# Starting the odd layer's first projections (gate logits and k0) at the end of the even layer, and reordering the y loads by token half

A Trainium2 kernel in Tile, reviewed for correctness before it was run.

## The reference

~~~python
import math
import jax
import jax.numpy as jnp
from jax import lax
import numpy as np
D_MODEL = 1024
BATCH = 1
SEQ = 1024
DEPTH = 2
N_EVEN = (DEPTH + 1) // 2
N_ODD = DEPTH // 2
RMS_EPS = 1e-6
A_WIDTH = D_MODEL
A_HEAD_DIM = 64
A_HEADS = A_WIDTH // A_HEAD_DIM
A_PATTERNS = ((128, 1), (512, 4), (2048, 16))
A_BLOCK = 128
B_WIDTH = D_MODEL
B_EXPAND = 128
B_HEADS = B_WIDTH // B_EXPAND
B_HEAD_DIM = B_WIDTH // B_HEADS
B_CHUNK = 64
EVEN_SIZES = (A_WIDTH, A_WIDTH, A_WIDTH, A_WIDTH, B_WIDTH, B_WIDTH, B_WIDTH, B_WIDTH)
EVEN_IN = sum(EVEN_SIZES)
EVEN_MIX = A_WIDTH + B_WIDTH
C_HEAD_K = 128
C_HEAD_V = 128
C_K_HEADS = D_MODEL // C_HEAD_K
C_V_HEADS = 2 * C_K_HEADS
C_KEY_WIDTH = C_K_HEADS * C_HEAD_K
C_VAL_WIDTH = C_V_HEADS * C_HEAD_V
C_CONV = 4
C_CHUNK = 64
C_CONV_CH = 2 * C_KEY_WIDTH + C_VAL_WIDTH
ODD_SIZES = (C_CONV_CH, C_VAL_WIDTH, C_V_HEADS, C_V_HEADS)
ODD_IN = sum(ODD_SIZES)
kernel_name = 'hybrid_dilated_hgrn2_gdn_trunk'
def _split(t, sizes):
    return jnp.split(t, np.cumsum(sizes)[:-1].tolist(), axis=-1)
def rms_norm(x, w):
    xf = x.astype(jnp.float32)
    y = xf * lax.rsqrt(jnp.mean(xf * xf, axis=-1, keepdims=True) + RMS_EPS)
    return (y * w.astype(jnp.float32)).astype(x.dtype)
def l2_normalize(x):
    return x * lax.rsqrt(jnp.sum(x * x, axis=-1, keepdims=True) + RMS_EPS)
def dilated_branch(q, k, v, window, dilation):
    bsz, s, h, dh = q.shape
    L = s // dilation
    nb = -(-L // A_BLOCK)
    Lp = nb * A_BLOCK
    steps = window // dilation
    def to_residue(t):
        t = t.reshape(bsz, L, dilation, h, dh).transpose(0, 2, 1, 3, 4)
        return jnp.pad(t, ((0, 0), (0, 0), (0, Lp - L), (0, 0), (0, 0)))
    def key_windows(t):
        t = jnp.pad(to_residue(t), ((0, 0), (0, 0), (A_BLOCK, 0), (0, 0), (0, 0)))
        t = t.reshape(bsz, dilation, nb + 1, A_BLOCK, h, dh)
        return jnp.concatenate([t[:, :, :-1], t[:, :, 1:]], axis=3)
    qr = to_residue(q).reshape(bsz, dilation, nb, A_BLOCK, h, dh)
    kw = key_windows(k)
    vw = key_windows(v)
    qpos = jnp.arange(nb)[:, None] * A_BLOCK + jnp.arange(A_BLOCK)[None, :]
    kpos = jnp.arange(nb)[:, None] * A_BLOCK - A_BLOCK + jnp.arange(2 * A_BLOCK)[None, :]
    dist = qpos[:, :, None] - kpos[:, None, :]
    valid = (dist >= 0) & (dist <= steps) & (kpos[:, None, :] >= 0)
    sc = jnp.einsum('brnqhd,brnkhd->brnhqk', qr, kw).astype(jnp.float32) * (A_HEAD_DIM ** -0.5)
    sc = jnp.where(valid[None, None, :, None], sc, -jnp.inf)
    m = jnp.max(sc, axis=-1, keepdims=True)
    p = jnp.exp(sc - m)
    den = jnp.sum(p, axis=-1, keepdims=True)
    o = jnp.einsum('brnhqk,brnkhd->brnqhd', p / den, vw.astype(jnp.float32))
    lse = jnp.swapaxes((m + jnp.log(den))[..., 0], -1, -2)
    def from_residue(t):
        t = t.reshape((bsz, dilation, Lp) + t.shape[4:])[:, :, :L]
        t = jnp.swapaxes(t, 1, 2)
        return t.reshape((bsz, s) + t.shape[3:])
    return from_residue(o), from_residue(lse)
def dilated_mixture_attention(q, k, v):
    outs, lses = [], []
    for window, dilation in A_PATTERNS:
        o, lse = dilated_branch(q, k, v, window, dilation)
        outs.append(o)
        lses.append(lse)
    wts = jax.nn.softmax(jnp.stack(lses), axis=0)
    return jnp.einsum('gbsh,gbshd->bshd', wts, jnp.stack(outs))
def hgrn2_chunked(q, f_logit, i, lb, norm_w):
    bsz, s, h, e = q.shape
    n = s // B_CHUNK
    q = q.astype(jnp.float32)
    i = i.astype(jnp.float32)
    lbh = lb.reshape(h, e)
    log_f = jnp.logaddexp(jnp.log(lbh), jnp.log1p(-lbh) + jax.nn.log_sigmoid(f_logit.astype(jnp.float32)))
    k = -jnp.expm1(log_f)
    def chunks(t):
        return t.reshape(bsz, n, B_CHUNK, h, t.shape[-1]).transpose(1, 0, 3, 2, 4)
    qc, kc, vc = chunks(q), chunks(k), chunks(i)
    gc = jnp.cumsum(chunks(log_f), axis=-2)
    causal = jnp.tril(jnp.ones((B_CHUNK, B_CHUNK), dtype=bool))
    def step(state, inp):
        qb, kb, vb, gb = inp
        o_inter = jnp.einsum('bhce,bhev->bhcv', qb * jnp.exp(gb), state)
        diff = gb[:, :, :, None, :] - gb[:, :, None, :, :]
        decay = jnp.exp(jnp.where(causal[:, :, None], diff, -jnp.inf))
        attn = jnp.einsum('bhie,bhje,bhije->bhij', qb, kb, decay)
        o = o_inter + jnp.einsum('bhij,bhjv->bhiv', attn, vb)
        g_last = gb[:, :, -1]
        k_tail = kb * jnp.exp(g_last[:, :, None, :] - gb)
        new_state = state * jnp.exp(g_last)[..., None] + jnp.einsum('bhce,bhcv->bhev', k_tail, vb)
        return new_state, o
    state0 = jnp.zeros((bsz, h, e, i.shape[-1]), jnp.float32)
    _, o = lax.scan(step, state0, (qc, kc, vc, gc))
    o = o.transpose(1, 0, 3, 2, 4).reshape(bsz, s, h, i.shape[-1])
    return rms_norm(o, norm_w)
def even_mixer(hn, w_in, w_out, lb, hgrn_norm_w):
    bsz, s, _ = hn.shape
    aq, ak, av, ag, bq, bf, bi, bg = _split(hn @ w_in, EVEN_SIZES)
    shp_a = (bsz, s, A_HEADS, A_HEAD_DIM)
    a_out = dilated_mixture_attention(aq.reshape(shp_a), ak.reshape(shp_a), av.reshape(shp_a))
    b_out = hgrn2_chunked(bq.reshape(bsz, s, B_HEADS, B_EXPAND), bf.reshape(bsz, s, B_HEADS, B_EXPAND),
                          bi.reshape(bsz, s, B_HEADS, B_HEAD_DIM), lb, hgrn_norm_w)
    mixed = jnp.concatenate([
        a_out.reshape(bsz, s, A_WIDTH).astype(hn.dtype) * jax.nn.silu(ag),
        b_out.reshape(bsz, s, B_WIDTH).astype(hn.dtype) * jax.nn.silu(bg)], axis=-1)
    return mixed @ w_out
def causal_depthwise_conv(x, w):
    return lax.conv_general_dilated(x, w[:, None, :].astype(x.dtype), window_strides=(1,),
                                    padding=[(w.shape[0] - 1, 0)],
                                    dimension_numbers=('NWC', 'WIO', 'NWC'),
                                    feature_group_count=x.shape[-1])
def gated_delta_rule_chunked(q, k, v, g, beta):
    bsz, s, h, dk = q.shape
    dv = v.shape[-1]
    n = s // C_CHUNK
    def chunks(t):
        return t.reshape(bsz, n, C_CHUNK, h, -1).transpose(0, 3, 1, 2, 4)
    qc, kc, vc = chunks(q), chunks(k), chunks(v)
    bc = chunks(beta[..., None])
    gcum = jnp.cumsum(chunks(g[..., None])[..., 0], axis=-1)
    causal = jnp.tril(jnp.ones((C_CHUNK, C_CHUNK), dtype=bool))
    strict = jnp.tril(jnp.ones((C_CHUNK, C_CHUNK), dtype=bool), -1)
    decay = jnp.exp(jnp.where(causal, gcum[..., :, None] - gcum[..., None, :], -jnp.inf))
    kb = kc * bc
    lower = jnp.where(strict, jnp.einsum('bhnid,bhnjd->bhnij', kb, kc) * decay, 0.0)
    a_mat = lower + jnp.eye(C_CHUNK, dtype=jnp.float32)
    rhs = jnp.concatenate([vc * bc, kb * jnp.exp(gcum)[..., None]], axis=-1)
    sol = lax.linalg.triangular_solve(a_mat, rhs, left_side=True, lower=True, unit_diagonal=True)
    u, w = sol[..., :dv], sol[..., dv:]
    attn_qk = jnp.einsum('bhnid,bhnjd->bhnij', qc, kc) * decay
    q_dec = qc * jnp.exp(gcum)[..., None]
    k_tail = kc * jnp.exp(gcum[..., -1:] - gcum)[..., None]
    g_last = jnp.exp(gcum[..., -1])
    def step(state, inp):
        u_n, w_n, a_n, qd_n, kt_n, gl_n = inp
        v_new = u_n - jnp.einsum('bhcd,bhdv->bhcv', w_n, state)
        o = jnp.einsum('bhcd,bhdv->bhcv', qd_n, state) + jnp.einsum('bhij,bhjv->bhiv', a_n, v_new)
        new_state = state * gl_n[..., None, None] + jnp.einsum('bhcd,bhcv->bhdv', kt_n, v_new)
        return new_state, o
    xs = tuple(jnp.moveaxis(t, 2, 0) for t in (u, w, attn_qk, q_dec, k_tail, g_last))
    state0 = jnp.zeros((bsz, h, dk, dv), jnp.float32)
    _, o = lax.scan(step, state0, xs)
    return o.transpose(1, 0, 3, 2, 4).reshape(bsz, s, h, dv)
def odd_mixer(hn, w_in, conv_w, dt_bias, a_log, norm_w, w_out):
    bsz, s, _ = hn.shape
    qkv, z, b_logit, a_logit = _split(hn @ w_in, ODD_SIZES)
    qkv = jax.nn.silu(causal_depthwise_conv(qkv, conv_w)).astype(jnp.float32)
    q, k, v = _split(qkv, (C_KEY_WIDTH, C_KEY_WIDTH, C_VAL_WIDTH))
    rep = C_V_HEADS // C_K_HEADS
    q = jnp.repeat(l2_normalize(q.reshape(bsz, s, C_K_HEADS, C_HEAD_K)), rep, axis=2) * (C_HEAD_K ** -0.5)
    k = jnp.repeat(l2_normalize(k.reshape(bsz, s, C_K_HEADS, C_HEAD_K)), rep, axis=2)
    v = v.reshape(bsz, s, C_V_HEADS, C_HEAD_V)
    beta = jax.nn.sigmoid(b_logit.astype(jnp.float32))
    g = -jnp.exp(a_log.astype(jnp.float32)) * jax.nn.softplus(a_logit.astype(jnp.float32) + dt_bias.astype(jnp.float32))
    o = gated_delta_rule_chunked(q, k, v, g, beta)
    o = rms_norm(o, norm_w) * jax.nn.silu(z.astype(jnp.float32).reshape(bsz, s, C_V_HEADS, C_HEAD_V))
    return o.reshape(bsz, s, C_VAL_WIDTH).astype(hn.dtype) @ w_out
def setup_inputs(seed: int = 0) -> dict:
    key = jax.random.key(seed)
    ks = jax.random.split(key, 16)
    f32 = jnp.float32
    nrm = lambda k, shp, sc: jax.random.normal(k, shp, f32) * sc
    dt = jnp.exp(jax.random.uniform(ks[10], (N_ODD, C_V_HEADS), f32, math.log(1e-3), math.log(1e-1)))
    return {
        'x': nrm(ks[0], (BATCH, SEQ, D_MODEL), 1.0),
        'norm_w': 1.0 + nrm(ks[1], (DEPTH, D_MODEL), 0.02),
        'final_norm_w': 1.0 + nrm(ks[2], (D_MODEL,), 0.02),
        'even_w_in': nrm(ks[3], (N_EVEN, D_MODEL, EVEN_IN), D_MODEL ** -0.5),
        'even_w_out': nrm(ks[4], (N_EVEN, EVEN_MIX, D_MODEL), EVEN_MIX ** -0.5),
        'hgrn_lb_logits': nrm(ks[5], (N_EVEN, B_HEADS * B_EXPAND), 0.1),
        'hgrn_norm_w': 1.0 + nrm(ks[6], (N_EVEN, B_HEAD_DIM), 0.02),
        'odd_w_in': nrm(ks[7], (N_ODD, D_MODEL, ODD_IN), D_MODEL ** -0.5),
        'odd_conv_w': nrm(ks[8], (N_ODD, C_CONV, C_CONV_CH), C_CONV ** -0.5),
        'odd_dt_bias': jnp.log(jnp.expm1(dt)),
        'odd_a_log': jnp.log(jax.random.uniform(ks[9], (N_ODD, C_V_HEADS), f32, 1.0, 16.0)),
        'odd_norm_w': 1.0 + nrm(ks[11], (N_ODD, C_HEAD_V), 0.02),
        'odd_w_out': nrm(ks[12], (N_ODD, C_VAL_WIDTH, D_MODEL), C_VAL_WIDTH ** -0.5),
    }
def reference(x, norm_w, final_norm_w, even_w_in, even_w_out, hgrn_lb_logits, hgrn_norm_w,
              odd_w_in, odd_conv_w, odd_dt_bias, odd_a_log, odd_norm_w, odd_w_out):
    lb_all = jnp.cumsum(jax.nn.softmax(hgrn_lb_logits.astype(jnp.float32), axis=0), axis=0)
    lb_all = jnp.maximum(lb_all - lb_all[0:1], 0.0)
    h = x
    for layer in range(DEPTH):
        hn = rms_norm(h, norm_w[layer])
        j = layer // 2
        if layer % 2 == 0:
            h = h + even_mixer(hn, even_w_in[j], even_w_out[j], lb_all[j], hgrn_norm_w[j])
        else:
            h = h + odd_mixer(hn, odd_w_in[j], odd_conv_w[j], odd_dt_bias[j], odd_a_log[j],
                              odd_norm_w[j], odd_w_out[j])
    return rms_norm(h, final_norm_w)
_drawn_inputs = setup_inputs
def setup_inputs(seed=0):
    import zlib
    import numpy as np
    out = dict(_drawn_inputs(seed))
    spreads = {}
    factors = {'final_norm_w': 2.783, 'hgrn_norm_w': 5.788, 'odd_norm_w': 5.654}
    for name, (base, spread) in spreads.items():
        noise = np.random.default_rng([zlib.crc32(name.encode()), seed]).standard_normal(out[name].shape)
        drawn = base * np.exp(spread * noise) if base else spread * noise
        out[name] = jnp.asarray(drawn.astype(out[name].dtype))
    for name, factor in factors.items():
        out[name] = (out[name] * factor).astype(out[name].dtype)
    return out
~~~

## The kernel before

This version passed the check below.

Parts that the change does not touch are left out, as marked.

~~~python
from contextlib import ExitStack
from itertools import chain
import numpy as np
import concourse.bass as bass
import concourse.tile as tile
from concourse import mybir
from concourse._compat import with_exitstack
F32 = mybir.dt.float32
F32R = mybir.dt.float32r
BF16 = mybir.dt.bfloat16
I32 = mybir.dt.int32
AF = mybir.ActivationFunctionType
ALU = mybir.AluOpType
PSUM = bass.MemoryType.PSUM
DRAM = bass.MemoryType.DRAM
P = 128
D = 1024
T = 1024
NT = T // P
KC = D // P
EPS = 1e-6
NW = 7
NFAR = 6
WG = 32 * NFAR + 256
C_ID = 0
C_G = C_ID + 128
C_TRI = C_G + WG
C_MA = C_TRI + 128
C_LV = C_MA + 128
C_ID32 = C_LV + 5 * 16
C_T0 = C_ID32 + 32
C_PM = C_T0 + 512
C_ALL = C_PM + 128
# ... lines 34 to 62 left out
class Plan:
    SEM = {"PE": 500, "DVE": 250, "ACT": 250, "POOL": 250, "SP": 250}
    OWN = 40
# ... lines 66 to 69 left out
    def add(self, key, f, name, a, kw):
        out = [z for z in (a[0], kw.get("accum_out")) if z is not None]
        ins = [z for z in (*a[1:], *kw.values()) if isinstance(z, bass.AP) and z is not kw.get("accum_out")]
        self.ops.append(dict(key=key, f=f, name=name, a=a, kw=kw, out=out, ins=ins, i=len(self.ops), want=len(self.ops) - self.lead))
    def early(self, lead, steps):
        while True:
            old, self.lead = self.lead, lead
# ... lines 77 to 182 left out
    def run(self):
# ... lines 184 to 223 left out
        while done_n < n:
            best = None
            for k in keys:
                if ready[k]:
                    s = max(free[k], min(at[i] for i in ready[k]))
                    if best is None or s < best[0]:
                        best = s, k
            if best is None:
                raise RuntimeError("the order of the tiles' places does not work out")
            s, k = best
            i = min((i for i in ready[k] if at[i] <= s), key=lambda i: ops[i]["want"])
            ready[k].remove(i)
            held, got = self.times(ops[i], last)
# ... lines 237 to 242 left out
    def give(self):
        order = sorted(range(len(self.ops)), key=lambda i: (self.starts[i], i))
        ops, self.ops = self.ops, None
        for i in order:
            ops[i]["f"](*ops[i]["a"], **ops[i]["kw"])
class Lane:
    def __init__(self, plan, key, engine):
        self.plan, self.key, self.engine = plan, key, engine
    def __getattr__(self, name):
        f = getattr(self.engine, name)
        def call(*a, **kw):
            if self.plan.ops is None:
                return f(*a, **kw)
            self.plan.add(self.key, f, name, a, kw)
        return call
@with_exitstack
def trunk_kernel(ctx: ExitStack, tc: tile.TileContext, x, ew, ewo, ow, owab, owo, nw, fnw, lbl, hnw,
# ... lines 260 to 264 left out
    cp = ctx.enter_context(tc.tile_pool(name="cp", bufs=1))
    wp = ctx.enter_context(tc.tile_pool(name="wp", bufs=3))
    hp = ctx.enter_context(tc.tile_pool(name="hp", bufs=1))
    dp = ctx.enter_context(tc.tile_pool(name="dp", bufs=1, space=DRAM))
    pp = ctx.enter_context(tc.tile_pool(name="pp", bufs=1, space=PSUM))
    BANKS = {"pj": 2, "a": 2, "b": 2, "c": 1, "d": 1}
    def bank(tag, shape, name):
        return pp.tile(shape, F32, name=name, tag=tag, bufs=BANKS[tag])
    ident = cp.tile([P, 128], F32, name="ident")
    epsc = cp.tile([P, 1], F32, name="epsc")
    dve.memset(epsc, EPS)
    def load_row(dst, row):
        sync.dma_start(dst, bass.AP(tensor=row.tensor, offset=row.offset, ap=[[0, P], [1, row.shape[-1]]]))
    queue = [(ew[i], 4) for i in (*range(16, 32), *range(16))] + [(ewo[g], 4) for g in range(8)] + [(owab, 0)]
    for i in (21, *sorted(range(24), key=lambda i: (i // 3, 1, i) if i % 3 < 2 else (i // 3 + 2, i == 2, i + 4.5 * (i == 2)))):
        queue += [(ow[i], 4)]
    queue += [(w, 4) for w in [owo[g] for g in range(8)]]
    queue = iter(enumerate(queue))
    def cut(src, hi, lo, name):
        raw = wp.tile([P, 512], F32, name=f"raw{name}", tag="raw", bufs=2)
        sync.dma_start(raw, src)
        act.copy(hi, raw)
        dve.tensor_tensor(lo, raw, hi.bitcast(F32), op=ALU.subtract)
    def unit_steps(parts, i, src, n):
        for g in range(n):
            hi = wp.tile([P, 512], F32R, name=f"w{i}_hi{g}", tag="hi", bufs=NW)
            lo = wp.tile([P, 512], F32R, name=f"w{i}_lo{g}", tag="lo", bufs=NW)
            cut(src[:, g * 512:(g + 1) * 512], hi, lo, f"w{i}_{g}")
            parts.append((hi, lo))
            yield
    def load_unit():
        i, (src, n) = next(queue, (0, (None, 0)))
        if src is owab:
            raw = wp.tile([P, KC * 32], F32, name="wab", tag="lo", bufs=NW)
            sync.dma_start(raw, src)
            return raw
        parts = []
        drain(unit_steps(parts, i, src, n))
        return parts
    ahead = []
    def unit(first=lambda: None):
        w = ahead.pop() if ahead else load_unit()
        first()
        ahead.append(load_unit())
        return w
    def by_k(w, n):
        m = 512 // n
        return [[z[:, k % m * n:k % m * n + n] for z in w[k // m]] for k in range(KC)]
    def mm3(ps, lh, ll, rh, rl, start, stop):
        pe.matmul(ps, lh, rh, start=start, stop=False)
        pe.matmul(ps, lh, rl, start=False, stop=False)
        pe.matmul(ps, ll, rh, start=False, stop=stop)
    def mix(main, fill, scale=1.0):
        debt = 0.0
        for need in main:
            debt += need * scale
            while debt > 0:
                did = next(fill, None)
                if did is None:
                    break
                debt -= did
    def blend(side, fill, scale=1.0):
        debt = 0.0
        for need, did in side:
            yield did
            debt += need * scale
            while debt > 0:
                did = next(fill, None)
                if did is None:
                    break
                debt -= did
                yield did
        yield from fill
    def drain(fill):
        for _ in fill:
            pass
    HN = {}
    def hn_tiles():
        for n in ("hi", "lo"):
            HN[n] = [hp.tile([P, 4, T], F32R, name=f"hn_{n}{i}", tag=f"{n}{i}") for i in range(2)]
    def hn(part, k, s):
        return HN[part][k // 4][:, k % 4, s]
    def rsqrt(y, x, tmp):
        dve.tensor_scalar(y.bitcast(I32), x.bitcast(I32), -0.5, 1597463007.0, op0=ALU.mult, op1=ALU.add)
# ... lines 349 to 352 left out
    def norm_stats(src, t, sm, scr, parts=1):
        ss = sm.tile([P, 2], F32, name=f"ss{t}", tag="ss", bufs=3)
# ... lines 355 to 360 left out
        sd = sm.tile([P, 1], F32, name=f"sd{t}", tag="sd", bufs=3)
        act.activation(sd, ss, AF.Sqrt, bias=epsc, scale=1.0 / D)
        rs = sm.tile([P, 1], F32, name=f"rs{t}", tag="rs", bufs=3)
        dve.reciprocal(rs, sd)
        return rs
    def norm_T(src, t, sm, nwb, xn):
        rs = norm_stats(src, t, sm, xn)
        dve.scalar_tensor_tensor(xn, src, rs, nwb, op0=ALU.mult, op1=ALU.mult)
        for h in range(2):
            ps = bank("a", [P, 4, 128], f"nt{t}_{h}")
            for c in range(4):
                pe.transpose(ps[:, c, :], xn[:, (4 * h + c) * 128:(4 * h + c + 1) * 128], ident)
            hi = HN["hi"][h][:, :, t * 128:(t + 1) * 128]
            act.copy(hi, ps)
            dve.tensor_tensor(HN["lo"][h][:, :, t * 128:(t + 1) * 128], ps, hi.bitcast(F32), op=ALU.subtract)
    def proj_cols(w, c, name, evac, halves=(0, 1), mid=None):
        w = by_k(w[2 * c:2 * c + 2], 128)
        for half in halves:
            ps = bank("pj", [P, 512], f"{name}_{half}")
            s = slice(half * 512, half * 512 + 512)
            for k, (hi, lo) in enumerate(w):
                mm3(ps, hi, lo, hn("hi", k, s), hn("lo", k, s), k == 0, k == KC - 1)
                if k == KC - 1:
                    if mid and half == 0:
                        mid()
                    evac(s, ps)
                if k % 2:
                    yield 1.3
    def proj_toks(w, name, evac, mid={}):
        w = by_k(w, 256)
        for t in range(NT):
            ps = bank("pj", [P, 256], f"{name}_{t}")
            s = slice(t * 128, t * 128 + 128)
            for k, (hi, lo) in enumerate(w):
                mm3(ps, hn("hi", k, s), hn("lo", k, s), hi, lo, k == 0, k == KC - 1)
                if k == KC - 1:
                    evac(t, ps)
                if k % 4 == 3:
                    yield 1.3
            if t in mid:
                mid[t]()
    def out_proj(groups, y_parts, hres, after, tags, lead=0.0, spread=False):
        n_ = 0
        y = [y_parts(groups[0])]
        drain(y_steps(*y[0]))
        for g in groups:
            yh, yl = y.pop()[:2]
            steps = iter(())
            if spread:
                w = ahead.pop()
                if g < groups[-1]:
                    y.append(y_parts(g + 1))
                    steps = y_steps(*y[0])
                i, (src, n) = next(queue)
                ahead.append([])
                steps = chain(steps, unit_steps(ahead[0], i, src, n))
            else:
                if g < groups[-1]:
                    w = unit(lambda: (y.append(y_parts(g + 1)), drain(y_steps(*y[0]))))
                else:
                    w = unit()
            if lead and g == groups[0]:
                yield lead
            order = [(t, h) for t in range(NT) for h in range(2)]
            if lead and g == groups[0]:
                order = order[8:] + order[:8]
            elif g < 7:
                order.sort(key=lambda z: z[1])
            for m, (t, half) in enumerate(order):
                s = slice(t * 128, t * 128 + 128)
                n = slice(half * 512, half * 512 + 512)
                ps = bank(tags[n_ % len(tags)], [P, 512], f"op{g}_{t}_{half}")
                n_ += 1
                for c in range(2):
                    mm3(ps, yh[c][:, s], yl[c][:, s], *w[2 * half + c], c == 0, c == 1)
                src, dst = hres(t, g)
                dve.tensor_tensor(dst[:, n], src[:, n], ps, op=ALU.add)
                if g == 7 and half:
                    after(t)
                if m % 3 != 2 and (m < 10 if lead and g == groups[0] else g < groups[-1] or m > 6):
                    next(steps, None)
                yield 1.3
            drain(steps)
    def y_steps(yh, yl, row, then=None):
        for c in range(2):
            for half in range(2):
                n = slice(half * 512, half * 512 + 512)
                cut(ymix[row + c * 128:row + c * 128 + 128, n], yh[c][:, n], yl[c][:, n], f"y{row}_{c}_{half}")
                yield
        if then:
            then()
    def y_tile(tag, g):
        y = hp.tile([P, 2, 2, T], F32R, name=f"yp{tag}_{g}", tag=tag)
        return [y[:, 0, c, :] for c in range(2)], [y[:, 1, c, :] for c in range(2)]
    ymix = dp.tile([2 * D, T], F32, name="ymix")
    h1 = dp.tile([T, D], F32, name="h1")
    def even_layer(es):
        ep = es.enter_context(tc.tile_pool(name="ev", bufs=2))
        sm = es.enter_context(tc.tile_pool(name="evs", bufs=2))
        BIGS = {"X0": 2, "X1": 2, "v": 3, "sg": 2, "y": 2}
        HGS = {"q": 2, "f": 2, "AT": 2, "tot": 2, "osb": 2, "kn": 1, "S": 1, "nwb": 1, "x": 2}
        WAY = {"nwb": 1, "yh": 2, "yl": 2, "xn": 2, "h4": 1, "h5": 1, "h6": 1, "h7": 1}
        pool_of = {}
        stage = ExitStack()
        def open_stage(name, tags=()):
            stage.close()
            p_ = stage.enter_context(tc.tile_pool(name=name, bufs=1))
            pool_of.clear()
            pool_of.update({t: (p_, n) for t, n in dict(tags).items()})
            pool_of.update({t: (ep, n) for t, n in BIGS.items()})
            return p_
        def big(tag, name, shape=(P, 1024), dt=F32):
            p_, n = pool_of[tag]
            return p_.tile(list(shape), dt, name=name, tag=tag, bufs=n)
# ... lines 475 to 477 left out
        warm = sm.tile([P, 2], F32, name="warm", bufs=1)
        act.activation(warm[:, 0:1], epsc, AF.Exp)
        nl = lbl.shape[0]
        lb, le, lm, ls, lb1 = (sm.tile([P, 8], F32, name=f"lb{i}", bufs=1) for i in range(5))
        lt = sm.tile([P, nl, 8], F32, name="lt", bufs=1)
# ... lines 483 to 509 left out
        masks = sm.tile([P, 5, 16], F32, name="lvm", bufs=1)
        sync.dma_start(masks, cst[:, C_LV:C_LV + 80].rearrange("p (l c) -> p l c", l=5))
        id32 = sm.tile([P, 32], F32, name="id32", bufs=1)
        sync.dma_start(id32, cst[:, C_ID32:C_ID32 + 32])
        hw = sm.tile([P, 1], F32, name="hw", bufs=1)
        sync.dma_start(hw, hnw)
        def values(b, name, copies):
            w = unit()
            V[b], V[b + 1] = (big("v", f"{name}{i}", (P, NT, 128)) for i in (b, b + 1))
            def ev(t, ps):
# ... lines 520 to 522 left out
        def hgrn_in(b):
# ... lines 524 to 537 left out
            def gate(w, c, i):
                sg = SG[i] = big("sg", f"bsg{i}")
                def ev(s, ps):
                    act.activation(sg[:, s], ps, AF.Sigmoid)
                    dve.tensor_tensor(sg[:, s], ps, sg[:, s], op=ALU.mult)
                yield from proj_cols(w, c, f"bg{i}", ev)
            w = unit()
            if b % 2 == 0:
                for half in range(2):
                    yield from proj_cols(w, 0, f"bq{b}", ev_q, (half,))
                    yield from proj_cols(w, 1, f"bf{b}", ev_f, (half,))
                rest()
                yield from values(b, "bi", (act.copy, act.copy))
            else:
                yield from gate(w, 0, b - 1)
                yield from proj_cols(w, 1, f"bq{b}", ev_q)
                w = unit()
                yield from proj_cols(w, 0, f"bf{b}", ev_f)
                rest()
                yield from gate(w, 1, b)
        INS, V, SG = {}, {}, {}
        def hgrn_chain(b):
            (q, qt, kt, f), v = INS[b], V[b]
            AT = big("AT", f"AT{b}", (P, NT, 128))
            AD = sm.tile([P, NT, 32], F32, name=f"AD{b}", tag="ql")
# ... lines 563 to 566 left out
            for c in range(NT):
                for r in range(4):
                    s = slice(c * 128 + 32 * r, c * 128 + 32 * r + 32)
                    pe.matmul(dg[32 * r:32 * r + 32, c, :], kt[:, s], q[:, s], start=True, stop=True)
            dve.tensor_tensor(AD, dg, id32[:, None, :].to_broadcast([P, NT, 32]), op=ALU.mult)
# ... lines 572 to 627 left out
            S = big("S", f"bS{b}", (P, NT, 128))
# ... lines 629 to 640 left out
            ss = sm.tile([P, NT], F32, name=f"bss{b}", tag="bss")
            for h in range(2):
# ... lines 643 to 649 left out
                for c in range(4 * h, 4 * h + 4):
                    jk = sm.tile([P, 128], BF16, name=f"bj{b}_{c}", tag="bj")
                    act.activation(jk, ops[:, c - 4 * h, :], AF.Square, accum_out=ss[:, c:c + 1])
                yield 1.0
            sd = sm.tile([P, NT], F32, name=f"bsd{b}", tag="bsd")
            act.activation(sd, ss, AF.Sqrt, bias=epsc, scale=1.0 / 128)
            rs = sm.tile([P, NT], F32, name=f"brs{b}", tag="brs")
# ... lines 657 to 693 left out
        def blocks(p, h):
            if not h:
                VD[p] = dp.tile([P, T], F32, name=f"vd{p}")
                sync.dma_start(VD[p], V[p].rearrange("p t d -> p (t d)"))
            vd = VD[p]
            V4 = at.tile([P, 4, NT // 2, 128], F32, name=f"V4{h}_{p}", tag=f"V4{h}")
# ... lines 700 to 703 left out
            if h:
                VF = at.tile([P, NFAR, 128], F32, name=f"VF{p}", tag="VF")
# ... lines 706 to 709 left out
        def scores(p, i, den):
# ... lines 711 to 716 left out
            S = [bank("a", [P, 512], f"S{p}_{i}_{e}") for e in range(2)]
# ... lines 718 to 727 left out
            Pm = at.tile([P, 2, WG], F32, name=f"P{p}_{i}", tag="Pm", bufs=2)
            mx = sm.tile([P, 2], F32, name=f"mx{p}_{i}", tag="mx", bufs=3)
# ... lines 730 to 732 left out
            nmx = sm.tile([P, 2], F32, name=f"nm{p}_{i}", tag="nmx", bufs=3)
# ... lines 734 to 740 left out
        def near(vb, o, j):
            n = 2 if j < NT - 1 else 1
            for b in range(4):
                s = j * WG + 32 * (NFAR + 4 + b)
                for a in range(4):
                    r = slice(32 * a, 32 * a + 32)
                    for e in range(2):
                        d = slice(64 * e, 64 * e + 64)
                        x = PB[r, e, s:s + 32]
                        if n == 2:
                            x = PB[r, e, s:s + 2 * (WG - 128)].rearrange("p (n x) -> p n x", n=2)[:, :, 0:32]
                        pe.matmul(o[a][d, 32 * j:32 * j + 32 * n], vb[j // 4][r, b, j % 4, d], x, start=j == 0 and b == 0,
                                  stop=False, skip_group_check=True)
        def distant(vb, o, js):
            for j in js:
                s, n = (j + 2) * WG + 32 * (NFAR - 1), NFAR - j
                for a in range(4):
                    r = slice(32 * a, 32 * a + 32)
                    for e in range(2):
                        d = slice(64 * e, 64 * e + 64)
                        x = PB[r, e, s:s + n * (WG - 32)].rearrange("p (n x) -> p n x", n=n)[:, :, 0:32]
                        pe.matmul(o[a][d, 32 * (j + 2):256], vb[2][r, j, d], x, start=False, stop=j == NFAR - 1,
                                  skip_group_check=True)
        def weigh(p):
# ... lines 765 to 767 left out
            rs = sm.tile([2 * NT, 128], F32, name=f"rs_{p}", tag="rs_")
            act.copy(rs, rp)
            rdd = dp.tile([2 * NT, 128], F32, name=f"rdd{p}")
# ... lines 771 to 774 left out
            for h in range(2):
                n = slice(512 * h, 512 * h + 512)
                pool.tensor_tensor(y[:, n], y[:, n], SG[p][:, n], op=ALU.mult)
        def write(p):
# ... lines 779 to 783 left out
        def attn(p):
            den = sm.tile([P, NT, 2], F32, name=f"den{p}", tag="den")
# ... lines 786 to 789 left out
            for i in range(NT):
# ... lines 791 to 799 left out
                yield 2.6
                if i == 1 and p:
                    write(p - 1)
                turn(i, Pm, w0)
                if i == 5 and p < 7:
                    blocks(p + 1, 0)
                if i == NT - 1:
                    rd = RD[p] = sm.tile([P, 2, NT], F32, name=f"rd{p}", tag="rd")
# ... lines 808 to 812 left out
        O, VB, VD, Y, RD = {}, {}, {}, {}, {}
        h, h2, ready, asked = [], [], [4, 5, 6, 7, 0, 1, 2, 3], set()
        def out_first(groups, tags, lead=0.0, spread=False):
            if not h:
                lo = hp.tile([P, 4, D], F32, name="hres", tag="lo1")
                h.extend([big(n, f"hres{t}") for t, n in enumerate(("X0", "X1", "v", "sg"))] + [lo[:, t, :] for t in range(4)])
            yield from out_proj(groups, y_parts, hres, after, tags, lead, spread)
        def load_h(n):
            for t in [ready.pop(0) for _ in range(min(n, len(ready)))]:
                sync.dma_start(h[t], x[t * 128:(t + 1) * 128, :])
        def hres(t, g):
            if g == 0 and t not in asked:
                asked.add(t)
                load_h(1)
            if g >= 4 and not h2:
                h2.extend(h[:4] + [big(f"h{t}", f"hresb{t}") for t in range(4, 8)])
            return (h2 if g > 4 else h)[t], (h2 if g >= 4 else h)[t]
        def y_parts(g):
            if g < 7:
                return *y_tile(("hi0", "hi1", "lo0")[g % 3], g), (g * 256 + D) % (2 * D), None if g else lambda: load_h(2)
            yh = [big("yh", f"yh{c}", dt=F32R) for c in range(2)]
            yl = [big("yl", f"yl{c}", dt=F32R) for c in range(2)]
            return yh, yl, D - 256
        def after(t):
            if t == 0:
# ... lines 838 to 842 left out
        nwb1 = []
        drain(hgrn_in(0))
        for b in range(8):
            fill = hgrn_in(b + 1) if b < 7 else attn_in(0)
            mix(hgrn_chain(b), fill, 1.2)
            drain(fill)
        at = open_stage("at")
        G = at.tile([P, WG], F32, name="G")
        sync.dma_start(G, cst[:, C_G:C_G + WG])
        PM = at.tile([P, 128], F32, name="PM")
        sync.dma_start(PM, cst[:, C_PM:C_PM + 128])
        PB = at.tile([P, 2, NT * WG + 192], F32, name="PB")
        with tc.manual_schedule(engines={mybir.EngineType.PE}):
            for p in range(7):
                fill = attn_in(p + 1)
                mix(attn(p), fill, 1.0)
                drain(fill)
        with tc.manual_schedule(engines={mybir.EngineType.PE, mybir.EngineType.DVE}):
            fill = out_first(range(4), ["pj"], 6.0, True)
            mix(attn(7), fill, 1.0)
            weigh(7)
            for n in range(2):
                mix(iter([1.3]), fill)
                near(VB[7], O[7], NT - 2 + n)
                mix(iter([2.6]), fill)
                distant(VB[7], O[7], (range(2), range(2, NFAR))[n])
            mix(iter([2.6]), fill)
            write(7)
            drain(fill)
        open_stage("wy", WAY)
        drain(out_first(range(4, 8), ["pj", "b"]))
        stage.close()
    with ExitStack() as es:
        even_layer(es)
    gcd = dp.tile([P, 128], F32, name="gcd")
    def odd_layer(es):
        plan.ops = []
        sp = es.enter_context(tc.tile_pool(name="od", bufs=1))
        gt = {n: sp.tile([P, NT, 16], F32, name=f"g_{n}") for n in ("beta", "gc", "ngc", "eg", "nbeg", "etl", "egl")}
        MA = sp.tile([P, 128], F32, name="MA")
        sync.dma_start(MA, cst[:, C_MA:C_MA + 128])
        cws = sp.tile([P, 32, 4], F32, name="cws")
        sync.dma_start(cws, cw)
        ow_ = sp.tile([P, 1], F32, name="onws")
        sync.dma_start(ow_, onw)
        dve.tensor_scalar(ow_, ow_, 0.5, None, op0=ALU.mult)
        def gates():
            cs = sp.tile([P, 4, 128], F32, name="gcs_", tag="T64")
            tri, ones, dt, ea = cs[:, 0, :], cs[:, 1, :], cs[:, 2, 0:16], cs[:, 2, 16:32]
            sync.dma_start(tri, cst[:, C_TRI:C_TRI + 128])
            id32 = cs[:, 2, 32:64]
            sync.dma_start(id32, cst[:, C_ID32:C_ID32 + 32])
            dve.memset(ones, 1.0)
            load_row(dt, dtb)
            load_row(ea, alog)
            act.activation(ea, ea, AF.Exp)
            w = unit().rearrange("p (k j) -> p k j", k=KC)
            ab = sp.tile([P, T], F32, name="ab", tag="LpQ")
            for half in range(2):
                p = bank("pj", [P, 512], f"abp{half}")
                s = slice(half * 512, half * 512 + 512)
                for k in range(2):
                    for r in range(4):
                        for part in ("hi", "lo"):
                            pe.matmul(p[32 * r:32 * r + 32], w[:, 2 * r + k], hn(part, 2 * r + k, s).bitcast(F32),
                                      start=k == 0 and part == "hi", stop=k == 1 and part == "lo")
                act.copy(ab[:, s], p)
                yield (9 if not half else 0.0), 2.6
            yield 1.0, 0.0
            tp = bank("c", [P, NT, 32], "abt")
            for c in range(NT):
                pe.matmul(tp[:, c, :], ab[:, c * 128:(c + 1) * 128], id32, start=True, stop=True)
            yield 3, 1.6
            act.activation(gt["beta"], tp[:, :, 0:16], AF.Sigmoid)
            tmp = sp.tile([P, 6, NT, 16], F32, name="gtmp", tag="L", bufs=2)
            a_, u, w_, l_, d_, g = (tmp[:, i] for i in range(6))
            dve.tensor_tensor(a_, tp[:, :, 16:32], dt[:, None, :].to_broadcast([P, NT, 16]), op=ALU.add)
            dve.scalar_tensor_tensor(u, a_, -1.0, a_, op0=ALU.mult, op1=ALU.max)
# ... lines 921 to 946 left out
        KT, KN, SC, Q, BV, CQ, SS, VT, US = {}, {}, {}, {}, {}, {}, {}, {}, {}
        def conv(w, c, tile_no, name, dst, mid=None):
            ub = sp.tile([P, T + 3], F32, name=f"u{name}", tag="ub")
            dve.memset(ub[:, 0:3], 0.0)
            a = []
            def ev(s, ps):
                act.copy(ub[:, 3 + s.start:3 + s.stop], ps)
                if not a:
                    a.append(dst())
                act.activation(a[0][:, s], ub[:, 3 + s.start:3 + s.stop], AF.Copy, scale=cws[:, tile_no, 3:4])
# ... lines 957 to 960 left out
                dve.scalar_tensor_tensor(a[0][:, s], ub[:, s], 1.0, a[0][:, s], op0=ALU.add, op1=ALU.mult)
            yield from proj_cols(w, c, f"p{name}", ev, mid=mid)
        def turn_qk(src, ss, name):
            tps = []
            for h in range(2):
# ... lines 966 to 968 left out
                for c in range(4):
                    jk = sp.tile([P, 128], BF16, name=f"j{name}_{h}_{c}", tag="jkq", bufs=2)
# ... lines 971 to 973 left out
        def k_tile(j):
            KT[j] = sp.tile([P, T], F32, name=f"kT{j}", tag="kT", bufs=3)
            return KT[j]
        def q_tile(j):
            Q[j] = sp.tile([P, T], F32, name=f"q{j}", tag="q", bufs=2)
            return Q[j]
        def turn_q(j):
            CQ[j] = sp.tile([P, NT], F32, name=f"cq{j}", tag="cq", bufs=3)
            ss = sp.tile([P, NT], F32, name=f"qss{j}", tag="qss", bufs=2)
            turn_qk(Q[j], ss, f"tq{j}")
            dve.tensor_scalar(CQ[j], ss, 4.0 * EPS, 128.0 * EPS, op0=ALU.add, op1=ALU.mult)
        def turn_k(j):
            ss = sp.tile([P, NT], F32, name=f"kss{j}", tag="kss", bufs=2)
            tps = turn_qk(KT[j], ss, f"tk{j}")
            rn = sp.tile([P, NT], F32, name=f"rn{j}", tag="rn", bufs=2)
            tm = sp.tile([P, NT], F32, name=f"rt{j}", tag="rt", bufs=2)
# ... lines 990 to 992 left out
            sc = SC[j] = sp.tile([P, 3, NT, 2], F32, name=f"sc{j}", tag="sc", bufs=3)
# ... lines 994 to 996 left out
            kn = KN[j] = sp.tile([P, NT, 128], F32, name=f"kn{j}", tag="kn", bufs=3)
            for h in range(2):
                (dve.tensor_copy if h else act.copy)(kn[:, 4 * h:4 * h + 4, :], tps[h])
        def v_tile(j, e):
            VT[e] = sp.tile([P, T], F32, name=f"vT{j}_{e}", tag="cv")
            return VT[e]
        def turn_v(j, e):
            if e == 0:
                BV[j] = sp.tile([P, NT, 2, 128], F32, name=f"bv{j}", tag="bv", bufs=2)
            for h in range(2):
# ... lines 1007 to 1010 left out
                dve.tensor_tensor(BV[j][:, 4 * h:4 * h + 4, e, :], tp, b_.to_broadcast([P, 4, 128]), op=ALU.mult)
        def proj(j):
            if j > 1 and j != 2:
                yield from way_out(j - 2)
            w = unit()
            late = (lambda: turn_q(j - 1)) if j else (lambda: turn_k(0))
            k = lambda mid: conv(w, 0, 9 + j, f"k{j + 1}", lambda: k_tile(j + 1), mid)
            v = lambda mid: conv(w, 1, 16 + 2 * j, f"v{j}_0", lambda: v_tile(j, 0), mid)
            tk = lambda: turn_k(j + 1)
            tv = lambda: turn_v(j, 0)
            if j == 2:
                yield from v(late)
# ... lines 1023 to 1026 left out
                yield from out
                tv = lambda: (turn_v(j, 0), turn_k(j + 1))
            elif j < 7:
                yield from k(late)
                yield from v(tk)
            else:
                yield from v(late)
            w = unit()
            yield from conv(w, 0, 17 + 2 * j, f"v{j}_1", lambda: v_tile(j, 1), tv)
            yield from conv(w, 1, j, f"q{j}", lambda: q_tile(j), lambda: turn_v(j, 1))
        GATE = 8
        G7 = []
        def gate(hh, w, e, then=lambda h: None):
            def ev(s, ps):
                h = s.start // 512
                g = G7[0][:, e, h, :] if hh == 7 else sp.tile([P, 512], F32, name=f"g{hh}_{e}_{h}", tag="g", bufs=2)
                act.activation(g, ps, AF.Tanh, scale=0.5)
                dve.scalar_tensor_tensor(g, g, 1.0, ps, op0=ALU.add, op1=ALU.mult)
                then(h, g)
            yield from proj_cols(w, e, f"oz{hh}_{e}", ev)
        def normed(hh):
            bv, ss, cq = BV[hh], SS[hh], CQ[hh]
            dve.scalar_tensor_tensor(ss, ss, 1.0 / 128, cq[:, :, None].to_broadcast([P, NT, 2]), op0=ALU.mult, op1=ALU.add)
            rs = sp.tile([P, NT, 2], F32, name=f"ors{hh}", tag="ors", bufs=2)
            tm = sp.tile([P, NT, 2], F32, name=f"ort{hh}", tag="ort")
# ... lines 1052 to 1055 left out
        def gated(hh, e, h, g):
            y = sp.tile([P, 512], F32, name=f"oy{hh}_{e}_{h}", tag="oy", bufs=2)
# ... lines 1058 to 1068 left out
        def gate7():
            G7.append(sp.tile([P, 2, 2, 512], F32, name="g7", tag="L", bufs=2))
# ... lines 1071 to 1084 left out
        def invert(hh):
            kT = KT[hh]
            L = sp.tile([P, 16, 128], F32, name=f"L{hh}", tag="L", bufs=2)
            Lg = sp.tile([P, 16, 32], F32, name=f"Lg{hh}", tag="Lg")
# ... lines 1089 to 1108 left out
            Lp = sp.tile([P, 32, 32], F32, name=f"Lp{hh}", tag="LpQ")
            dve.transpose(Lp, Lg.rearrange("p u j -> p j u")[:, :, None, :].to_broadcast([P, 32, 2, 16]))
            Tp = sp.tile([P, 32, 16], F32, name=f"Tp{hh}", tag="Tp")
            sync.dma_start(Tp, cst[:, C_T0:C_T0 + 512].rearrange("p (i j) -> p i j", i=32))
            for k in range(31):
                n = k // 2 + 1
                tm = sp.tile([P, 31, 16], F32, name=f"tm{hh}_{k}", tag="tm")
# ... lines 1116 to 1118 left out
            Tn = sp.tile([P, 16, 32], F32, name=f"Tn{hh}", tag="tm")
            dve.transpose(Tn.rearrange("p u (j h) -> p j h u", h=2), Tp.rearrange("p i j -> p j i"))
            Un = sp.tile([P, 16, 32], F32, name=f"Un{hh}", tag="Lg")
            dve.transpose(Un, Tn)
            U = L
            T64 = sp.tile([64, 16, 64], F32, name=f"T64_{hh}", tag="T64")
# ... lines 1125 to 1132 left out
            Q_ = sp.tile([P, 16, 64], F32, name=f"Q{hh}", tag="LpQ")
# ... lines 1134 to 1150 left out
            for b in range(2):
                r = slice(32 * b, 32 * b + 32)
                pool.tensor_copy(U[r, :, r], Un[r])
            yield 2.0, 1.8
# ... lines 1155 to 1175 left out
        def recur(hh):
            kT, kn, q, bv, U = KT[hh], KN[hh], Q[hh], BV[hh], US[hh]
            ss = SS[hh] = sp.tile([P, NT, 2], F32, name=f"oss{hh}", tag="oss", bufs=2)
            def decay_a(c):
                DA = sp.tile([P, 2, 128], F32, name=f"A{hh}_{c}", tag="A", bufs=4)
# ... lines 1181 to 1185 left out
            def attend(c):
                DA = ahead_a.pop()
                if c < NT - 1:
                    ahead_a.append(decay_a(c + 1))
                qk = bank("d", [P, 128], f"qk{hh}_{c}")
                s = slice(c * 128, (c + 1) * 128)
                pe.matmul(qk, kT[:, s], q[:, s], start=True, stop=True)
                dve.tensor_tensor(DA, qk[:, None, :].to_broadcast([P, 2, 128]), DA, op=ALU.mult)
# ... lines 1194 to 1196 left out
            A = attend(0)
            St = None
            for c in range(NT):
                col = [slice(2 * hh + e, 2 * hh + e + 1) for e in range(2)]
                s = slice(c * 128, (c + 1) * 128)
                if c:
                    ks = bank("b", [P, 2, 128], f"ks{hh}_{c}")
                    pe.matmul(ks, kT[:, s], St, start=True, stop=True)
                    r_ = sp.tile([P, 2, 128], F32, name=f"r{hh}_{c}", tag="r")
# ... lines 1206 to 1210 left out
                    oq = sp.tile([P, 2, 128], F32, name=f"oq{hh}_{c}", tag="oq")
# ... lines 1212 to 1219 left out
                if c < NT - 1:
                    vt = sp.tile([P, 2, 128], F32, name=f"vt{hh}_{c}", tag="vt")
                    dve.tensor_tensor(vt, vp, gt["etl"][:, c, 2 * hh:2 * hh + 2, None].to_broadcast([P, 2, 128]), op=ALU.mult)
                vn = sp.tile([P, 2, 128], F32, name=f"vn{hh}_{c}", tag="vn")
                act.copy(vn, vp)
                yield 1.0
                if c < NT - 1:
                    kv = bank("b", [P, 2, 128], f"kv{hh}_{c}")
                    pe.matmul(kv, kn[:, c, :], vt, start=True, stop=True)
                    Sn = sp.tile([P, 2, 128], F32, name=f"S{hh}_{c}", tag="S", bufs=2)
# ... lines 1230 to 1239 left out
                A = attend(c + 1) if c < NT - 1 else None
# ... lines 1241 to 1244 left out
                for e in range(2):
                    jk = sp.tile([P, 128], BF16, name=f"oj{hh}_{c}_{e}", tag="jk", bufs=2)
# ... lines 1247 to 1249 left out
        def hres(t, g=None):
            r = hr[t // 4][:, t % 4, :]
            return (r, r) if g is not None else r
        def y_parts(g):
            if g:
                return *y_tile(f"lo{g % 2}", 8 + g), g * 256
            yh = [sp.tile([P, T], F32R, name=f"oyh{c}", tag="kT", bufs=3) for c in range(2)]
            yl = [sp.tile([P, T], F32R, name=f"oyl{c}", tag="kn", bufs=3) for c in range(2)]
            def then():
                for t in range(NT):
                    sync.dma_start(hres(t), h1[t * 128:(t + 1) * 128, :])
            return yh, yl, 0, then
        def after(t):
            o = sp.tile([P, D], F32, name=f"fo{t}", tag="kn", bufs=3)
            rs = norm_stats(hres(t), f"f{t}", sp, o, 2 if t == NT - 1 else 1)
            m = D // 2 if t == NT - 1 else D
            for n in range(0, D, m):
                dve.scalar_tensor_tensor(o[:, n:n + m], hres(t)[:, n:n + m], rs, nwf[:, n:n + m], op0=ALU.mult, op1=ALU.mult)
                sync.dma_start(out[t * 128:(t + 1) * 128, n:n + m], o[:, n:n + m])
        def out_last(groups, tags):
            if not hr:
                hr.extend(hp.tile([P, 4, D], F32, name=f"hr{i}", tag=f"hi{i}") for i in range(2))
            yield from out_proj(groups, y_parts, hres, after, tags)
        def seq(*gs):
            for g in gs:
                yield from g
        def start():
            yield from conv(unit(), 0, 8, "k0", lambda: k_tile(0))
            yield from proj(0)
        fill = blend(plan.early(10000, gates()), start())
        while 0 not in KN:
            next(fill)
        drain(blend(plan.early(10000, invert(0)), fill, 0.8))
        for hh in range(8):
            fill = proj(hh + 1) if hh < 7 else seq(way_out(6), gate7(), out_last(range(3), ["pj"]))
            if hh < 7:
                fill = blend(invert(hh + 1), fill, 0.8)
            mix(recur(hh), fill, 2.8)
            drain(fill)
        nwf = sp.tile([P, D], F32, name="nwf", tag="ub")
        load_row(nwf, fnw)
        drain(blend(way_out7(), out_last(range(3, 8), ["pj", "b"])))
        plan.run()
        with tc.manual_schedule(engines={getattr(mybir.EngineType, n) for n in ("PE", "DVE", "Activation", "Pool", "SP")}):
# ... lines 1294 to 1296 left out
def host_layout(a):
# ... lines 1298 to 1302 left out
    for s, z in zip(r128[::2], r128[1::2]):
        cols += [[4096 + s, 5120 + s], [np.r_[6144 + s, 6144 + z]], [7168 + s, 4096 + z], [5120 + z, 7168 + z]]
    def unit(w, c):
        return np.concatenate([w[:, i].reshape(KC, P, len(i)).transpose(1, 0, 2).reshape(P, -1) for i in c], 1)
    def rows(w):
        return w.reshape(8, 2, P, 2, 512).transpose(0, 2, 3, 1, 4).reshape(8, P, 2 * D)
# ... lines 1309 to 1314 left out
    r = {
        "x": a["x"].reshape(T, D),
        "ew": np.stack([unit(ew, c) for c in cols]),
        "ewo": rows(np.concatenate([ewo[D:], ewo[:D]])),
        "ow": np.stack([unit(ow, c) for c in ocols]),
        "owab": unit(ow, [np.r_[6144:6176]]),
        "owo": rows(a["odd_w_out"][0]),
        "nw": a["norm_w"],
# ... lines 1323 to 1332 left out
_INS = ["x", "ew", "ewo", "ow", "owab", "owo", "nw", "fnw", "lbl", "hnw", "cw", "dtb", "alog", "onw", "cst"]
def kernel(**inputs):
# ... lines 1335 to 1339 left out
    for name in _INS:
        a = host[name]
        arrays[f"in_{name}_dram"] = a
        args.append(nc.dram_tensor(f"in_{name}_dram", a.shape, mybir.dt.from_np(a.dtype), kind="ExternalInput").ap())
    args.append(nc.dram_tensor("out_0_dram", (T, D), F32, kind="ExternalOutput").ap())
# ... lines 1345 to 1349 left out
~~~

## The change

The tensor engine should not idle at the boundary between the layers. The first half of the gate-logit matmuls and the first half of the k0 projection are therefore issued at the end of the even layer, into the two "pj" banks. A `begun` dictionary hands the finished PSUM tiles and their weights to `gates()` and `conv()`, which then only evacuate them. The y tiles are also split half by half, beginning with the half that the output projection reads first.

~~~diff
--- before.py
+++ after.py
@@ -372,13 +372,31 @@
                 pe.transpose(ps[:, c, :], xn[:, (4 * h + c) * 128:(4 * h + c + 1) * 128], ident)
             hi = HN["hi"][h][:, :, t * 128:(t + 1) * 128]
             act.copy(hi, ps)
             dve.tensor_tensor(HN["lo"][h][:, :, t * 128:(t + 1) * 128], ps, hi.bitcast(F32), op=ALU.subtract)
+    def ab_half(w, half):
+        w = w.rearrange("p (k j) -> p k j", k=KC)
+        p = bank("pj", [P, 512], f"abp{half}")
+        s = slice(half * 512, half * 512 + 512)
+        for k in range(2):
+            for r in range(4):
+                for part in ("hi", "lo"):
+                    pe.matmul(p[32 * r:32 * r + 32], w[:, 2 * r + k], hn(part, 2 * r + k, s).bitcast(F32),
+                              start=k == 0 and part == "hi", stop=k == 1 and part == "lo")
+        return p
+    begun = {}
     def proj_cols(w, c, name, evac, halves=(0, 1), mid=None):
         w = by_k(w[2 * c:2 * c + 2], 128)
         for half in halves:
+            s = slice(half * 512, half * 512 + 512)
+            ps = begun.pop((name, half), None)
+            if ps is not None:
+                if mid and half == 0:
+                    mid()
+                evac(s, ps)
+                yield 1.3
+                continue
             ps = bank("pj", [P, 512], f"{name}_{half}")
-            s = slice(half * 512, half * 512 + 512)
             for k, (hi, lo) in enumerate(w):
                 mm3(ps, hi, lo, hn("hi", k, s), hn("lo", k, s), k == 0, k == KC - 1)
                 if k == KC - 1:
                     if mid and half == 0:
@@ -401,9 +419,9 @@
                 mid[t]()
     def out_proj(groups, y_parts, hres, after, tags, lead=0.0, spread=False):
         n_ = 0
         y = [y_parts(groups[0])]
-        drain(y_steps(*y[0]))
+        drain(y_steps(*y[0], first=1 if lead else 0))
         for g in groups:
             yh, yl = y.pop()[:2]
             steps = iter(())
             if spread:
@@ -440,11 +458,11 @@
                 if m % 3 != 2 and (m < 10 if lead and g == groups[0] else g < groups[-1] or m > 6):
                     next(steps, None)
                 yield 1.3
             drain(steps)
-    def y_steps(yh, yl, row, then=None):
-        for c in range(2):
-            for half in range(2):
+    def y_steps(yh, yl, row, then=None, first=0):
+        for half in (first, 1 - first):
+            for c in range(2):
                 n = slice(half * 512, half * 512 + 512)
                 cut(ymix[row + c * 128:row + c * 128 + 128, n], yh[c][:, n], yl[c][:, n], f"y{row}_{c}_{half}")
                 yield
         if then:
@@ -870,8 +888,13 @@
             write(7)
             drain(fill)
         open_stage("wy", WAY)
         drain(out_first(range(4, 8), ["pj", "b"]))
+        begun["ab"] = unit()
+        begun["ab", 0] = ab_half(begun["ab"], 0)
+        begun["k"] = unit()
+        proj = proj_cols(begun["k"], 0, "pk0", lambda s, ps: begun.update({("pk0", 0): ps}), (0,))
+        drain(proj)
         stage.close()
     with ExitStack() as es:
         even_layer(es)
     gcd = dp.tile([P, 128], F32, name="gcd")
@@ -895,18 +918,13 @@
             dve.memset(ones, 1.0)
             load_row(dt, dtb)
             load_row(ea, alog)
             act.activation(ea, ea, AF.Exp)
-            w = unit().rearrange("p (k j) -> p k j", k=KC)
             ab = sp.tile([P, T], F32, name="ab", tag="LpQ")
+            w = begun.pop("ab")
             for half in range(2):
-                p = bank("pj", [P, 512], f"abp{half}")
+                p = begun.pop(("ab", half), None) or ab_half(w, half)
                 s = slice(half * 512, half * 512 + 512)
-                for k in range(2):
-                    for r in range(4):
-                        for part in ("hi", "lo"):
-                            pe.matmul(p[32 * r:32 * r + 32], w[:, 2 * r + k], hn(part, 2 * r + k, s).bitcast(F32),
-                                      start=k == 0 and part == "hi", stop=k == 1 and part == "lo")
                 act.copy(ab[:, s], p)
                 yield (9 if not half else 0.0), 2.6
             yield 1.0, 0.0
             tp = bank("c", [P, NT, 32], "abt")
@@ -1273,9 +1291,9 @@
         def seq(*gs):
             for g in gs:
                 yield from g
         def start():
-            yield from conv(unit(), 0, 8, "k0", lambda: k_tile(0))
+            yield from conv(begun.pop("k"), 0, 8, "k0", lambda: k_tile(0))
             yield from proj(0)
         fill = blend(plan.early(10000, gates()), start())
         while 0 not in KN:
             next(fill)
~~~

## The check

The check is the build for the chip, then a run in the instruction-level simulator with its race detector on. The run must end, and the outputs must be finite and agree with the reference within bounds. The ways it can end:

A. it passes
B. a data race: two accesses to the same memory (SBUF, PSUM or DRAM) that nothing orders, a PSUM bank conflict among them
C. a semaphore race: a wait that different increments can meet, or an increment or clear that is not ordered with a wait and can change what the wait sees
D. deadlock or hang: instructions wait on each other for ever, whether the build finds the cycle, the simulator stops, or the run times out
E. NaN or inf turns up in an output or on the way
F. wrong values: finite, but they differ from the reference by more than the check allows
G. a read of memory that was never written or still holds another tile's data, or an access out of bounds
H. the build refuses the kernel: no space, an operand or instruction that the hardware rules do not allow, or a check of the builder such as low-precision accumulation
I. the chip stops the program with an error

## The review, before the run

**Weights queue (safe).** The last even group's `unit()` preloads owab. `begun["ab"] = unit()` takes owab and loads ow[21]. `begun["k"] = unit()` takes ow[21] and loads the next unit. `proj(0)` then takes that one, so the order is as before.

**Weight slots (safe).** Only parts 0 and 1 of the first ow[21] load are read, because only c=0 is projected. Held "hi" tiles are 2+4=6 of 7. Held "lo" tiles are owab 1+2+4=7 of 7. The early loads need no release from the odd layer.

**PSUM "pj", two banks (safe).** `abp0` and `pk0_0` hold both banks into the odd layer. The next "pj" tile needs `act.copy(ab[:, s], p)` or the `ub` copy. Both copies have their inputs ready when the plan starts, so no cycle appears. The tiles live in `pp` and `wp`, which outlive `stage.close()`.

**HN (safe).** The last group's `after(t)` has run for all eight t before `ab_half`, so the normalized input is written. The matmul start/stop flags are unchanged.

**Names (safe).** `conv` calls `proj_cols` with `f"p{name}"`, that is "pk0", which matches the key in `begun`.

**`y_steps` (safe).** `(first, 1 - first)` still covers both halves for both c. Every caller passes a tuple that fits.

**Trace order of `gates()` against `start()` (least trust).** These generators are interleaved by `blend`, and only its debt counting keeps gate values written before they are used. The plan derives dependencies from the order in which operations are added, so a read traced too early gets no producer. The needs in `gates()` before its first write of `gt` are unchanged: 9, 0, 1.0, 3. What has changed is that half 0 of pk0 now yields once instead of four times.

Before the change, each step cost 1.3:
- Need 9 took seven steps: pk0_0 ×4 and pk0_1 ×3.
- Need 1.0 took the last pk0_1 step.
- Need 3 left a debt of 2.6, so it took pk1_0 at k=1 and k=3, with k=5 at most through rounding.
- `gates()` then wrote `gt["beta"]`. `turn_k(0)`, the `mid` of pk1_0 at k=7, had not run.

After the change:
- Need 9 takes seven steps: pk0_0 ×1, pk0_1 ×4, pk1_0 at k=1 and k=3. The debt is −0.1.
- Need 1.0 makes it 0.9 and takes pk1_0 at k=5. The debt is −0.4.
- Need 3 makes it 2.6, so pk1_0 at k=7 runs and calls `mid()`, which is `turn_k(0)`.

At that moment `gates()` is suspended at `yield 3, 1.6`, just before `act.activation(gt["beta"], tp[:, :, 0:16], AF.Sigmoid)`. No gate tile in `gt` has been written yet.

`turn_k` fills `sc = SC[j]`, shaped `[P, 3, NT, 2]`. The norm factor `rn` is only `[P, NT]`, so the last axis of 2 must be the pair of value heads. The three omitted lines must then multiply by gate values such as beta. Those reads are traced before any write of `gt`.

It gets worse. `turn_k(0)` also sets `KN[0]`, so `while 0 not in KN` ends there. `blend(plan.early(10000, invert(0)), fill, 0.8)` then runs the first part of `invert(0)` before `gates()` resumes. That part builds `L`, which needs the decays and betas.

The plan sees a read followed by a later write, so it orders the write after the read. Tile cannot repair this either. The `gt` tiles lie in the new "od" pool, so the reads hit unwritten bytes or bytes of even-layer tiles. The simulator refuses both.

**Numerics.** Nothing else changes: the same matmuls run with the same splits.

Chances: A 6%, B 2%, C 1%, D 6%, E 9%, F 5%, G 64%, H 6%, I 1%.

Forecast: G

## The result

The version produced NaN or inf.

~~~text
NonfiniteError: gcd_14303 has 32768 nan elements, 100%
~~~

## The repair

A later version passed the same check. Against the failing version:

~~~diff
--- before.py
+++ after.py
@@ -919,19 +919,19 @@
             load_row(dt, dtb)
             load_row(ea, alog)
             act.activation(ea, ea, AF.Exp)
             ab = sp.tile([P, T], F32, name="ab", tag="LpQ")
             w = begun.pop("ab")
             for half in range(2):
                 p = begun.pop(("ab", half), None) or ab_half(w, half)
                 s = slice(half * 512, half * 512 + 512)
                 act.copy(ab[:, s], p)
-                yield (9 if not half else 0.0), 2.6
+                yield (5 if not half else 0.0), 2.6
             yield 1.0, 0.0
             tp = bank("c", [P, NT, 32], "abt")
             for c in range(NT):
                 pe.matmul(tp[:, c, :], ab[:, c * 128:(c + 1) * 128], id32, start=True, stop=True)
             yield 3, 1.6
             act.activation(gt["beta"], tp[:, :, 0:16], AF.Sigmoid)
             tmp = sp.tile([P, 6, NT, 16], F32, name="gtmp", tag="L", bufs=2)
             a_, u, w_, l_, d_, g = (tmp[:, i] for i in range(6))
             dve.tensor_tensor(a_, tp[:, :, 16:32], dt[:, None, :].to_broadcast([P, NT, 16]), op=ALU.add)
~~~

## Why

The fault lies in the hand-tuned step counts that hold `gates()` ahead of its readers while operations are recorded. `plan.add` appends in call order, and `blend` decides that order only by its debt. No printed line says that gate values must be recorded before `turn_k(0)` or `invert(0)`.

The change made the first half of pk0 a lookup in `begun`. That half now yields 1.3 once instead of four times, while `yield (9 if not half else 0.0), 2.6` still asks for 9.

Before the change:
- Need 9 took seven steps: four of pk0_0 and three of pk0_1. The debt was then −0.1.
- Need 1.0 took the last step of pk0_1, leaving −0.4.
- Need 3 left 2.6 and took two steps of pk1_0, or three if rounding left a remainder.
- `turn_k(0)` is the `mid` of pk1_0 at k = 7, which is step 12. `gates()` resumed after step 10 or 11 and recorded `gt["beta"]` first.

After the change, `turn_k(0)` is step 9 (1 + 4 + 4). Need 9 takes steps 1 to 7 and need 1.0 takes step 8. Need 3 starts with a debt of 2.6 and takes step 9 while `gates()` is suspended at `yield 3, 1.6`.

Step 9 sets `KN[0]`, so `while 0 not in KN` ends there. The next statement, `drain(blend(plan.early(10000, invert(0)), fill, 0.8))`, runs `invert(0)` up to its first yield before `gates()` moves again.

`gcd` is a DRAM tile, `dp.tile([P, 128], F32, name="gcd")`, made just before the odd layer. The lines that write and read it are left out. The message fits a read of it recorded ahead of its write: memory never written is NaN in the simulator, and 100% of the elements were NaN. If Plan takes dependencies from the recording order (its dependency code is left out), it and Tile see such a read as the earlier access and have no producer to make it wait for.

The repair changes only 9 to 5. The three removed steps were worth 3.9, and the need falls by 4. Now:
- Need 5 takes four steps, leaving −0.2.
- Need 1.0 takes step 5, leaving −0.5.
- Need 3 takes steps 6 and 7, leaving −0.1.

`gates()` then records `gt["beta"]` after step 7, and `turn_k(0)` still comes at step 9. By this count and the passed check, that cures the order in this kernel rather than hiding the NaN. The order still rests on a number, so another change in step counts can break it again. A sturdier form would finish `gates()` before anything that reads its results is recorded (not run).

The passing version still contains `ab_half`, the early k0 half, the held "pj" banks and the new `y_steps` order. None of them is wrong by itself; the early k0 half matters only through the three yields that it removed.

Three things are not settled. It is not shown which access to `gcd` tripped the checker. It is not shown whether reads of `gt` in `turn_k(0)` were also early. The count 32768 is twice the 16384 elements of `gcd`; it equals one read broadcast to [128, 2, 128], but the access itself is left out.

## On a chip

If the read of `gcd` is indeed ordered ahead of its write, a chip would load whatever that DRAM held, and the gate decays of the odd layer could be wrong, possibly with no error. This rests on the code and the inferred recording order; no chip run is shown.

## The review in hindsight

The review found the cause and chose another letter: G, with E at 9%. The deciding step was right. It counted the steps and placed `turn_k(0)` inside need 3, with `gates()` "suspended at `yield 3, 1.6`". It then saw that `while 0 not in KN` lets `invert(0)` start before `gates()` resumes.

The letter went wrong at "The `gt` tiles lie in the new "od" pool, so the reads hit unwritten bytes or bytes of even-layer tiles." That considers only the SBUF tiles of that pool. It also leaves open which of the two outcomes comes first.

The printed line `gcd = dp.tile([P, 128], F32, name="gcd")` showed a second carrier beside `gt`: a fresh tile under its own name in the DRAM pool, made just before the odd layer. Its name and place suggest gate data, and it has no earlier tile whose bytes a read could be refused for. An early read of it gives NaN, which this check reported as E, although the wording of G also names a read of memory that was never written. The lines that use `gcd` are left out, so its exact reader could not be seen.

## What to carry to other kernels

When generators are interleaved by cost budgets and the recording order defines the dependencies, every yield is part of the ordering. If a change removes or merges yields on one side, recount the steps on both sides up to the first consumer, which may lie on the side that lost the yields, as here. A consumer recorded before its producer gets no wait on it. To forecast the symptom, check every buffer that the early reads reach: here the fresh DRAM tile `gcd` gave NaN, not a refused read.
